# A change to a kernel

A Trainium2 kernel in Tile. Each change is traced through the code before it is run; then its result is given, and at the end why.

## The inputs

From the reference program:

~~~python
D_MODEL = 2048
BATCH = 1
SEQ = 256
DEPTH = 1
MLA_HEADS = 16
Q_LORA_RANK = 512
KV_LORA_RANK = 512
QK_NOPE_DIM = 128
QK_ROPE_DIM = 64
V_HEAD_DIM = 128
ROPE_THETA = 10000.0
Q_BLOCK = 128
SSD_EXPAND = 2
SSD_D_INNER = SSD_EXPAND * D_MODEL
SSD_HEAD_DIM = 64
SSD_HEADS = SSD_D_INNER // SSD_HEAD_DIM
SSD_GROUPS = 8
SSD_STATE = 128
SSD_CONV = 5
SSD_CHUNK = 128
SSD_CONV_DIM = SSD_D_INNER + 2 * SSD_GROUPS * SSD_STATE
FFN_DIM = 5632
FFN_CONV = 3
EPS = 1e-6
IN_WIDTHS = (Q_LORA_RANK, KV_LORA_RANK, QK_ROPE_DIM,
             SSD_D_INNER, SSD_CONV_DIM, SSD_HEADS, SSD_HEADS,
             D_MODEL, D_MODEL)
IN_DIM = sum(IN_WIDTHS)
IN_SPLITS = [int(v) for v in np.cumsum(IN_WIDTHS)[:-1]]
kernel_name = "bidir_hybrid_mla_ssd_convffn"
~~~

The reference program's inputs, by name, type and shape:

~~~text
x: float32 [1, 256, 2048]
positions: int32 [1, 256]
norm_mix_w: float32 [1, 2048]
w_in: float32 [1, 2048, 15552]
q_norm_w: float32 [1, 512]
w_uq: float32 [1, 512, 3072]
kv_norm_w: float32 [1, 512]
w_ukv: float32 [1, 512, 4096]
w_o_attn: float32 [1, 2048, 2048]
ssd_conv_w: float32 [1, 5, 6144]
ssd_conv_b: float32 [1, 6144]
a_log_fwd: float32 [1, 64]
a_log_bwd: float32 [1, 64]
dt_bias_fwd: float32 [1, 64]
dt_bias_bwd: float32 [1, 64]
ssd_d: float32 [1, 64]
ssd_norm_w: float32 [1, 4096]
w_o_ssd: float32 [1, 4096, 2048]
w_out: float32 [1, 2048, 2048]
norm_ffn_w: float32 [1, 2048]
ffn_w_up: float32 [1, 2048, 11264]
ffn_conv_w: float32 [1, 3, 11264]
ffn_conv_b: float32 [1, 11264]
ffn_w_down: float32 [1, 5632, 2048]
norm_final_w: float32 [2048]
~~~

## The kernel

This version passes the check below. Parts that the changes do not touch are left out, as marked.

~~~python
import numpy as np
from contextlib import ExitStack
import concourse.bass as bass
import concourse.tile as tile
from concourse import mybir
from concourse._compat import with_exitstack
F32 = mybir.dt.float32
F32R = mybir.dt.float32r
I32 = mybir.dt.int32
AF = mybir.ActivationFunctionType
ALU = mybir.AluOpType
AX = mybir.AxisListType
P = 128
S = 256
D = 2048
KD = D // P
H_MLA = 16
G = 8
NFF = 44
EPS = 1e-6
QSCALE = (128 + 64) ** -0.5
_VEC = [("nmix", 16), ("qn", 4), ("kvn", 4), ("cw", 240), ("cb", 48), ("dtb", 1), ("alog", 1),
# ... lines 23 to 27 left out
NVEC = _o
C_ID, C_U, C_L, C_INVF, C_SGN = 0, 128, 256, 384, 385
NCONST = 386
TURN = (6.283203125, -1.7821788787841797e-05, 3.968374318722162e-09)
TURN12 = (-0.10137939453125, 2.629893454530935e-05)
TURN22 = (0.21441650390625, 1.3605068146772245e-05)
GS_IN = [(1, 0)] * 6 + [(1, 1), (1, 1)]
class Job:
    def __init__(self, src, nb, mm, evac):
        self.src, self.nb, self.mm, self.evac = src, nb, mm, evac
        self.sides, self.post = [], []
        self.whole = None
        self.quad = False
        self.low = None
        self.mate = False
        self.seven = False
        self.wide = False
        self.late = 0
        self.nh = (nb + 7) // 8
@with_exitstack
def tile_bidir_hybrid_layer(ctx: ExitStack, tc, xT, pos, vec, cst, w_in, w_r, w_v, w_qk, w_oa,
                            w_os, w_out, w_up, w_dn, out, RAWB=3, HB=5, NPG=29, NP1=18):
    nc = tc.nc
    cp = ctx.enter_context(tc.tile_pool(name="cp", bufs=1))
    wp = ctx.enter_context(tc.tile_pool(name="wp", bufs=1))
    pp = ctx.enter_context(tc.tile_pool(name="pp", bufs=1))
    gps = ctx.enter_context(tc.tile_pool(name="gps", bufs=4, space=bass.MemoryType.PSUM))
    sps = ctx.enter_context(tc.tile_pool(name="sps", bufs=4, space=bass.MemoryType.PSUM))
    dr = ctx.enter_context(tc.tile_pool(name="dr", bufs=1, space=bass.MemoryType.DRAM))
    act, dve, pe = nc.scalar, nc.vector, nc.tensor
    def page(shape, dt=F32, name="pg"):
        return pp.tile(shape, dt, tag="pg", bufs=NPG, name=name)
    def p1(shape=(P, S), dt=F32, name="p1"):
        return pp.tile(list(shape), dt, tag="p1", bufs=NP1, name=name)
    def gpsum(shape):
        return gps.tile(shape, F32, tag="g", name="g")
    def spsum(shape):
        return sps.tile(shape, F32, tag="s", name="s")
    def f32(ap):
        return ap.bitcast(F32)
    V = cp.tile([P, NVEC], F32, name="V")
    CT = cp.tile([P, NCONST], F32, name="CT")
    nc.scalar.dma_start(V[:, :16], vec[:, :16])
    xpg = []
    def load_x(q):
        t = page([P, 4, S], name=f"x{q}")
        nc.sync.dma_start(t, xT[:, 4 * q:4 * q + 4, :])
        xpg.append(t)
    ones = cp.tile([P, P], F32, name="ones")
    dve.memset(ones, 1.0)
    epsc = cp.tile([P, 1], F32, name="epsc")
    dve.memset(epsc, EPS)
    def vcol(name, i=0):
        o = VOFF[name] + i
        return V[:, o:o + 1]
    ident, U, L = (CT[:, o:o + P] for o in (C_ID, C_U, C_L))
    jobs = []
    raws = {}
    halves = []
    def load(i):
        if i >= len(jobs) or i in raws:
            return
        j = jobs[i]
        t = wp.tile([P, 16, P], F32, tag="raw", bufs=RAWB, name="raw")
        raws[i] = t
        if i == 0:
            for h in range(2):
                load_x(2 * h)
                nc.sync.dma_start(t[:, 8 * h:8 * h + 8, :], j.src[:, 8 * h:8 * h + 8, :])
                load_x(2 * h + 1)
        elif i == 1:
            for h in range(2):
                nc.sync.dma_start(t[:, 8 * h:8 * h + 8, :], j.src[:, 8 * h:8 * h + 8, :])
        elif j.wide:
            nc.sync.dma_start(t.rearrange("p (m k) c -> p m (k c)", m=8), j.src)
        elif j.quad:
            tq = t.rearrange("p (m k) c -> p m k c", m=4)
            for m, src in enumerate(j.src):
                nc.sync.dma_start(tq[:, m], src)
        else:
            nc.sync.dma_start(t[:, :j.nb, :], j.src)
    hl = {}
    hptr = [0]
    def hilo(wh, wl, v):
        act.activation(wh, v, AF.Copy)
        dve.tensor_sub(wl, v, f32(wh))
# ... lines 114 to 134 left out
    def split_to(n):
        while hptr[0] < min(n, len(halves)):
            i, h, nb = halves[hptr[0]]
            wh = wp.tile([P, 8, P], F32R, tag="wh", bufs=HB, name="wh")
            wl = wp.tile([P, 8, P], F32R, tag="wl", bufs=HB, name="wl")
# ... lines 140 to 157 left out
    def mm3(ps, wH, wL, xH, xL, first, last):
        pe.matmul(ps, lhsT=wH, rhs=xH, start=first, stop=False)
        pe.matmul(ps, lhsT=wH, rhs=xL, start=False, stop=False)
        pe.matmul(ps, lhsT=wL, rhs=xH, start=False, stop=last)
    def dense(src, nb, get, evac, cell=None, k0=0, ktot=None, merge=True, pool=gpsum):
        cell = {} if cell is None else cell
        ktot = nb if ktot is None else ktot
        def mm(h, n, wh, wl, ks=None):
            if k0 == 0 and h == 0 and "ps" not in cell:
                cell["ps"] = pool([P, 2, S] if merge else [P, S])
            ps = cell["ps"]
            for b in range(n) if ks is None else ks:
                k = k0 + 8 * h + b
                x = get(k)
                if merge:
                    pe.matmul(ps, lhsT=wh[:, b, :], rhs=x, start=k == 0, stop=False)
                else:
                    mm3(ps, wh[:, b, :], wl[:, b, :], x[:, 0, :], x[:, 1, :], k == 0, k == ktot - 1)
        def low(h, n, wl):
            for b in range(n):
                k = k0 + 8 * h + b
                pe.matmul(cell["ps"][:, 0, :], lhsT=wl[:, b, :], rhs=get(k)[:, 0, :], start=False,
                          stop=k == ktot - 1)
        def ev():
            if k0 + nb == ktot:
                evac(cell["ps"])
        j = Job(src, nb, mm, ev)
        if merge:
            j.low = low
        jobs.append(j)
        return j
    def quad(src, q, kt, get, evac):
        cell = {}
        def unit(u):
            def mm(h, n, wh, wl):
                if u == 0 and h == 0:
                    cell["ps"] = [gpsum([P, 512]), gpsum([P, 512])]
                wH, wL = (w.rearrange("p (k m) c -> p k (m c)", k=2) for w in (wh, wl))
                for kk in range(2):
                    k = 4 * u + 2 * h + kk
                    x = get(k)
                    for t in range(2):
                        ts = slice(t * P, (t + 1) * P)
                        ps = cell["ps"][t]
                        pe.matmul(ps, lhsT=x[:, 0, ts], rhs=wH[:, kk, :], start=k == 0, stop=False)
                        pe.matmul(ps, lhsT=x[:, 0, ts], rhs=wL[:, kk, :], start=False, stop=False)
                        pe.matmul(ps, lhsT=x[:, 1, ts], rhs=wH[:, kk, :], start=False, stop=k == kt - 1)
            def ev():
                if 4 * u + 4 == kt:
                    for t in range(2):
                        evac(q, t, cell["ps"][t])
            j = Job([src(4 * q + m)[:, 4 * u:4 * u + 4, :] for m in range(4)], 16, mm, ev)
            j.quad = True
            return j
        return [unit(u) for u in range(kt // 4)]
    def halves_sum(ps, o):
        act.activation(o, ps[:, 1, :], AF.Copy)
        dve.tensor_add(o, o, ps[:, 0, :])
    def sum_times(ps, r, o):
        if len(ps.shape) == 2:
            dve.tensor_mul(o, ps, r)
        else:
            halves_sum(ps, o)
            dve.tensor_mul(o, o, r)
    def token_sums(accs):
        ss = [spsum([P, 1]), spsum([P, 1])]
        for i, a in enumerate(accs):
            for c in range(2):
                pe.matmul(ss[c], lhsT=a[:, c * P:(c + 1) * P], rhs=ones[:, :1], start=i == 0,
                          stop=i == len(accs) - 1)
        return ss
    def rsqrt_tok(ss, n):
        r = cp.tile([P, 2], F32, tag="rt", bufs=3, name="rtok")
        for c in range(2):
            act.activation(r[:, c:c + 1], ss[c], AF.Sqrt, scale=1.0 / n, bias=epsc)
        dve.reciprocal(r, r)
        return r
    def diag(r):
        dg = p1((P, 2, P), name="dg")
        for c in range(2):
            dve.tensor_scalar(dg[:, c, :], ident, r[:, c:c + 1], None, ALU.mult)
        return dg
    def spread(dg):
        ps = spsum([P, S])
        for c in range(2):
            pe.matmul(ps[:, c * P:(c + 1) * P], lhsT=ones, rhs=dg[:, c, :], start=True, stop=True)
        return ps
    def rsqrt_of(accs, n, name):
        ps = spread(diag(rsqrt_tok(token_sums(accs), n)))
        r = p1(name=name)
        act.activation(r, ps, AF.Copy)
        return r
    nHL, xHL, r_x, xw = {}, {}, {}, {}
    def emit_xw(q):
        xw[q] = page([P, 4, S], name="xw")
        for k in range(4):
            dve.tensor_scalar(xw[q][:, k, :], xpg[q][:, k, :], vcol("nmix", 4 * q + k), None, ALU.mult)
    def emit_split(q, st):
        for b in range(2):
            t = page([P, 2, 2, S], F32R, name="xHL")
            v = xw[q][:, 2 * b:2 * b + 2, :]
            act.activation(t[:, 0], v, AF.Copy)
            dve.tensor_sub(t[:, 1], v, f32(t[:, 0]))
            st[2 * q + b] = t
    def emit_xsq():
        acc = page([P, 4, S], name="xacc")
        act.activation(acc, xpg[0], AF.Square)
        for q in range(1, 4):
            sq = page([P, 4, S], name="xsq")
            act.activation(sq, xpg[q], AF.Square)
            dve.tensor_add(acc, acc, sq)
        dve.tensor_add(acc[:, 0:2, :], acc[:, 0:2, :], acc[:, 2:4, :])
        r_x["acc"] = acc
    def emit_xr():
        acc = r_x.pop("acc")
        r_x["t"] = rsqrt_tok(token_sums([acc[:, 0, :], acc[:, 1, :]]), D)
        r_x["d"] = diag(r_x["t"])
    def emit_xr2():
        ps = spread(r_x.pop("d"))
        r_x["r"] = p1(name="r_x")
        act.activation(r_x["r"], ps, AF.Copy)
    def emit_n(q):
        dve.tensor_mul(xw[q], xw[q], r_x["r"].unsqueeze(1).broadcast_to([P, 4, S]))
        emit_split(q, nHL)
    def pair(st, k):
        return st[k // 2][:, :, k % 2, :]
    rot = {}
    rotD = dr.tile([32, 3, S], F32, name="rotD")
    def rope_tables():
# ... lines 287 to 294 left out
        MAGIC = 12582912.0
        def rounded(dst, src, scale):
            yield dve.tensor_scalar(dst, src, scale, MAGIC, ALU.mult, ALU.add)
            yield dve.tensor_scalar(dst, dst, MAGIC, None, ALU.subtract)
        def add_scaled(dst, src, c):
            yield dve.scalar_tensor_tensor(dst, src, c, dst, ALU.mult, ALU.add)
        def less_turns():
            yield from rounded(k, a, float(np.float32(1.0 / (2 * np.pi))))
            for c in TURN:
                yield from add_scaled(a, k, -c)
# ... lines 305 to 316 left out
        yield from less_turns()
        yield from add_scaled(a, t, 2 * float(np.pi))
        yield from less_turns()
        lim = float(np.nextafter(np.float32(np.pi), np.float32(0)))
        yield dve.tensor_scalar(a, a, lim, -lim, ALU.min, ALU.max)
        act.activation(sinT, a, AF.Sin)
        act.activation(nsinT, a, AF.Sin, scale=-1.0)
        yield act.activation(cosT, a, AF.Sin, scale=0.5)
        yield dve.tensor_mul(cosT, cosT, cosT)
        yield dve.tensor_scalar(cosT, cosT, -2.0, 1.0, ALU.mult, ALU.add)
# ... lines 327 to 333 left out
    def swapped(q, nb):
        sw = page([P, nb, S], name="sw")
        for i in range(4):
            o = 32 * (i ^ 1)
            nc.gpsimd.dma_start(sw[o:o + 32], q[32 * i:32 * i + 32])
        return sw
    def rotate(q, sw, nb):
        dve.tensor_mul(sw, sw, rot["s"].unsqueeze(1).broadcast_to([P, nb, S]))
        dve.tensor_mul(q, q, rot["c"].unsqueeze(1).broadcast_to([P, nb, S]))
        dve.tensor_add(q, q, sw)
    lat = {}
    def lat_evac(which, m):
        def ev(ps):
            if m == 0:
                lat[which] = page([P, 4, S], name=which)
                lat[which + "s"] = p1(name=which + "s")
            sq = lat[which + "s"] if m == 0 else p1(name="sq1")
            o = lat[which][:, m, :]
            if len(ps.shape) == 2:
                act.activation(o, ps, AF.Copy)
            else:
                halves_sum(ps, o)
            act.activation(sq, o, AF.Square)
            if m:
                dve.tensor_add(lat[which + "s"], lat[which + "s"], sq)
        return ev
    def lat_norm(which):
        u = cp.tile([P, 2], F32, tag="rt", bufs=3, name="u")
        ss = token_sums([lat[which + "s"]])
        for c in range(2):
            dve.tensor_mul(u[:, c:c + 1], ss[c], r_x["t"][:, c:c + 1])
        dve.tensor_mul(u, u, r_x["t"])
        v = rsqrt_tok([u[:, c:c + 1] for c in range(2)], 512)
        dve.tensor_mul(v, v, r_x["t"])
        lat[which + "v"] = v
    def lat_diag(which):
        lat[which + "d"] = diag(lat[which + "v"])
    def lat_norm2(which, wname):
        ps = spread(lat.pop(which + "d"))
        r = p1(name="r_" + which)
        act.activation(r, ps, AF.Copy)
        t = lat[which]
        for k in range(4):
            dve.scalar_tensor_tensor(t[:, k, :], t[:, k, :], vcol(wname, k), r, ALU.mult, ALU.mult)
        hi, lo = page([P, 4, S], F32R, name="latH"), page([P, 4, S], F32R, name="latL")
        act.activation(hi, t, AF.Copy)
        dve.tensor_sub(lo, t, f32(hi))
        lat[which + "HL"] = (hi, lo)
# ... lines 382 to 384 left out
    nacs = cp.tile([P, 2, 64], F32, name="nacs")
    wsuf = cp.tile([P, 2, 64], F32, name="wsuf")
    nea = cp.tile([P, 1], F32, name="nea")
    acsD = dr.tile([2, P, P], F32, name="acsD")
    def dt_evac(ps):
        v = p1(name="dtv")
        act.activation(v, ps[:, 1, :], AF.Identity, bias=vcol("dtb"))
        dve.tensor_add(v, v, ps[:, 0, :])
        dts["v"] = v
    def dt_softplus():
        v = dts["v"]
        tc.keep_in_program_order(act.activation(nea, vcol("alog"), AF.Exp))
        e, t, t2, o = p1(name="e"), p1(name="t"), p1(name="t2"), p1(name="o")
        tc.keep_in_program_order(act.activation(e, v, AF.Abs))
        act.activation(e, e, AF.Exp, scale=-1.0)
        dve.tensor_scalar(t, e, 2.0, None, ALU.add)
        dve.reciprocal(t, t)
# ... lines 402 to 414 left out
    def dt_tokens():
        ps = spsum([P, 2, S])
        for i, nm in enumerate(("dt", "a")):
            for c in range(2):
                pe.transpose(ps[:, i, c * P:(c + 1) * P], dts[nm][:, c * P:(c + 1) * P], ident)
        at = p1((P, 2, P), name="atok")
        act.activation(dtok, ps[:, 0, :].rearrange("p (c h) -> p c h", c=2), AF.Copy)
        act.activation(at, ps[:, 1, :].rearrange("p (c h) -> p c h", c=2), AF.Copy)
        dts["at"] = at
    def dt_cumsum():
        at = dts["at"]
# ... lines 426 to 431 left out
        act.activation(acs, ps, AF.Copy)
        act.activation(nacs, ps[:, :, :64], AF.Copy, scale=-1.0)
        w = p1((P, 2, 64), name="w")
        for c in range(2):
# ... lines 436 to 441 left out
    def dt_rows():
        ps = spsum([P, 2, P])
        for c in range(2):
            pe.transpose(ps[:, c, :], acs[:, c, :], ident)
        row = p1((P, 2, P), name="row")
        act.activation(row, ps, AF.Copy)
        for c in range(2):
            nc.sync.dma_start(acsD[c], row[:, c, :])
    qk, vv, rp, oT = {}, {}, {}, {}
    kr = {}
    def kr_evac(ps):
        t = p1((P, 1, S), name="krf")
        halves_sum(ps, t[:, 0, :])
        dts["krf"] = (t, swapped(t, 1))
    def kr_rope():
        t, sw = dts["krf"]
        rotate(t, sw, 1)
        kr["h"] = p1(dt=F32R, name="krH")
        act.activation(kr["h"], t[:, 0, :], AF.Copy)
        for b in range(2):
            z = kr[b] = p1(dt=F32R, name="krL")
            r, o = slice(64 * b, 64 * b + 64), slice(64 - 64 * b, 128 - 64 * b)
            dve.memset(f32(z[o]), 0.0)
            dve.tensor_sub(z[r], t[r, 0, :], f32(kr["h"][r]))
    def r_job(i):
        hi, lo = lat["qHL"]
        cell = {}
        def mm(h, n, wh, wl):
            ps = gpsum([P, 2, S])
            cell[h] = ps
            for b in range(2):
                for k in range(4):
                    mm3(ps[:, b, :], wh[:, 4 * b + k, :], wl[:, 4 * b + k, :], hi[:, k, :], lo[:, k, :],
                        k == 0, k == 3)
            t = page([P, 2, S], name="rf")
            act.activation(t, ps, AF.Copy)
            cell["f", h] = (t, swapped(t, 2))
        def ev():
            pass
        def ro():
            for h in range(2):
                q, sw = cell["f", h]
                rotate(q, sw, 2)
                t = page([P, 2, 2, S], F32R, name="rp")
                for j in range(2):
                    s0, s1 = slice(64 * j, 64 * j + 64), slice(64 - 64 * j, 128 - 64 * j)
                    act.activation(t[s0, j], q[s0], AF.Copy)
                    dve.tensor_sub(t[s1, j], q[s0], f32(t[s0, j]))
                rp[2 * i + h] = t
        j = Job(w_r[i], 16, mm, ev)
        jobs.append(j)
        return j, ro
    def v_job(i):
        hi, lo = lat["kvHL"]
        cell = {}
        def mm(h, n, wh, wl):
            if h == 0:
                cell["ps"] = [gpsum([P, 512]), gpsum([P, 512])]
            wH = wh.rearrange("p (k b) m -> p k (b m)", k=2)
            wL = wl.rearrange("p (k b) m -> p k (b m)", k=2)
            for t in range(2):
                ts = slice(t * P, (t + 1) * P)
                for kk in range(2):
                    k = 2 * h + kk
                    ps = cell["ps"][t]
                    pe.matmul(ps, lhsT=hi[:, k, ts], rhs=wH[:, kk, :], start=k == 0, stop=False)
                    pe.matmul(ps, lhsT=hi[:, k, ts], rhs=wL[:, kk, :], start=False, stop=False)
                    pe.matmul(ps, lhsT=lo[:, k, ts], rhs=wH[:, kk, :], start=False, stop=k == 3)
        def ev():
            vh, vl = page([P, 2, 512], F32R, name="vh"), page([P, 2, 512], F32R, name="vl")
            for t in range(2):
                act.activation(vh[:, t, :], cell["ps"][t], AF.Copy)
                dve.tensor_sub(vl[:, t, :], cell["ps"][t], f32(vh[:, t, :]))
            vv[i] = (vh, vl)
        j = Job(w_v[i], 16, mm, ev)
        jobs.append(j)
        return j
    def qk_job(i):
        def mm(h, n, wh, wl):
            hi, lo = lat["qHL" if h == 0 else "kvHL"]
            ps = gpsum([P, 2, S])
            for b in range(2):
                for k in range(4):
                    mm3(ps[:, b, :], wh[:, 4 * b + k, :], wl[:, 4 * b + k, :], hi[:, k, :], lo[:, k, :],
                        k == 0, k == 3)
            t = page([P, 2, 2, S], F32R, name="qk")
            act.activation(t[:, 0], ps, AF.Copy)
            dve.tensor_sub(t[:, 1], ps, f32(t[:, 0]))
            qk[i, h] = t
        j = Job(w_qk[i], 16, mm, lambda: None)
        jobs.append(j)
        return j
    att = {}
    def att1(h):
# ... lines 536 to 545 left out
        m = cp.tile([P, 6], F32, tag="sm", bufs=4, name="sm")
# ... lines 547 to 549 left out
        for c in range(2):
            act.activation(p[:, c, :], ps[:, c, :], AF.Exp, bias=m[:, c:c + 1], scale=QSCALE,
                           accum_out=m[:, 2 + c:3 + c])
        dve.reciprocal(m[:, 4:6], m[:, 2:4])
# ... lines 554 to 556 left out
    def att2(h):
        p = att.pop(h)
        ps = spsum([P, 2, S])
        for kb in range(2):
            for c in range(2):
                pe.transpose(ps[:, kb, c * P:(c + 1) * P], p[:, c, kb * P:(kb + 1) * P], ident)
        t = page([P, 2, 2, S], F32R, name="pT")
        act.activation(t[:, 0], ps, AF.Copy)
        dve.tensor_sub(t[:, 1], ps, f32(t[:, 0]))
        att[h, "T"] = t
    def att3(h):
        t = att.pop((h, "T"))
        vh, vl = vv[h // 4]
        d = slice((h % 4) * P, (h % 4) * P + P)
        ps = spsum([P, S])
        for kb in range(2):
            mm3(ps, vh[:, kb, d], vl[:, kb, d], t[:, 0, kb, :], t[:, 1, kb, :], kb == 0, kb == 1)
        if h % 2 == 0:
            oT[h // 2] = page([P, 2, 2, S], F32R, name="oT")
        o = oT[h // 2]
        act.activation(o[:, 0, h % 2, :], ps, AF.Copy)
        dve.tensor_sub(o[:, 1, h % 2, :], ps, f32(o[:, 0, h % 2, :]))
    ta, ts_ = {}, {}
    def gate_evac(store):
        def ev(q, t, ps):
            if t == 0:
                store[q] = page([P, 2, 512], name="gate")
            act.activation(store[q][:, t, :], ps, AF.Tanh, scale=0.5)
        return ev
    mixD = dr.tile([4, P, 2, 512], F32, name="mixD")
    def oa_evac(q, t, ps):
        g = ta[q]
        dve.scalar_tensor_tensor(g[:, t, :], g[:, t, :], 1.0, ps, ALU.add, ALU.mult)
        if t == 1:
            nc.sync.dma_start(mixD[q], g)
# ... lines 592 to 596 left out
    def conv5(ps, cb, o):
        u = p1(name="cu")
        halves_sum(ps, u)
        act.activation(o, u, AF.Identity, scale=vcol("cw", 2 * 48 + cb), bias=vcol("cb", cb))
        for k, a, b in ((0, slice(2, S), slice(0, S - 2)), (1, slice(1, S), slice(0, S - 1)),
                        (3, slice(0, S - 1), slice(1, S)), (4, slice(0, S - 2), slice(2, S))):
            dve.scalar_tensor_tensor(o[:, a], u[:, b], vcol("cw", k * 48 + cb), o[:, a], ALU.mult, ALU.add)
        act.activation(o, o, AF.Silu)
    def bc_evac(g, which):
        def ev(ps):
            o = p1(name="bcf")
            conv5(ps, (32 if which == "B" else 40) + g, o)
            hi, lo = p1(dt=F32R, name="bcH"), p1(dt=F32R, name="bcL")
            act.activation(hi, o, AF.Copy)
            dve.tensor_sub(lo, o, f32(hi))
            setattr(grp[g], which, (hi, lo))
        return ev
    def x_evac(g, j):
        def ev(ps):
            if j == 0:
                grp[g].x = page([P, 4, S], name="xs")
            conv5(ps, 4 * g + j, grp[g].x[:, j, :])
        return ev
    def z_evac(g, j):
        def ev(ps):
            if j == 0:
                grp[g].z = page([P, 4, S], name="sz")
            z = grp[g].z[:, j, :]
            halves_sum(ps, z)
            act.activation(z, z, AF.Silu)
        return ev
    def ssd_load(g):
        q = grp[g]
        q.F, q.B_ = {}, {}
        for c in range(2):
            for d, st in ((0, q.F), (1, q.B_)):
                st[c] = page([P, 8, P], name="FB")
                r0 = 64 * d + 8 * g
                nc.sync.dma_start(st[c], acsD[c:c + 1, r0:r0 + 8, :].broadcast_to([P, 8, P]))
    def ssd_decay(g, c):
        q = grp[g]
        F, B = q.F[c], q.B_[c]
# ... lines 639 to 643 left out
        for h in range(8):
            i = 8 * g + h
            act.activation(F[:, h, :], F[:, h, :], AF.Identity, bias=nacs[:, c, i:i + 1])
            dve.scalar_tensor_tensor(F[:, h, :], B[:, h, :], acs[:, c, 64 + i:65 + i], F[:, h, :],
                                     ALU.subtract, ALU.min)
# ... lines 649 to 661 left out
    def ssd_p(g, c):
        q = grp[g]
        B = q.B_[c]
        for h in range(8):
            i = 8 * g + h
            act.activation(B[:, h, :], q.cL[:, c, :], AF.Copy, scale=dtok[:, c, 64 + i:65 + i])
            dve.scalar_tensor_tensor(B[:, h, :], q.cU[:, c, :], dtok[:, c, i:i + 1], B[:, h, :],
                                     ALU.mult, ALU.add)
    def ssd_g(g, c):
        q = grp[g]
        dve.tensor_mul(q.F[c], q.F[c], q.B_[c])
# ... lines 673 to 684 left out
    def ssd_y(g):
# ... lines 686 to 688 left out
        def cross(j0):
            px[j0] = spsum([P, 2, S])
            for b in range(2):
                js = slice((j0 + b) * P, (j0 + b + 1) * P)
                for c in range(2):
                    pe.matmul(px[j0][:, b, c * P:(c + 1) * P], lhsT=q.xw[:, 1 - c, js], rhs=q.cX[:, 1 - c, :],
                              start=True, stop=True)
        def own(j0):
            ps[j0] = spsum([P, 2, S])
            for b in range(2):
                for c in range(2):
                    for hh in range(2):
                        h = 2 * (j0 + b) + hh
                        pe.matmul(ps[j0][64 * hh:64 * hh + 64, b, c * P:(c + 1) * P],
                                  lhsT=q.xt[:, c, h * 64:h * 64 + 64], rhs=q.F[c][:, h, :], start=True, stop=True)
# ... lines 704 to 707 left out
        for j0 in (0, 2):
# ... lines 709 to 711 left out
            for b in range(2):
                dve.scalar_tensor_tensor(y[:, b, :], q.x[:, j0 + b, :], vcol("dsk", 4 * g + j0 + b),
                                         ps[j0][:, b, :], ALU.mult, ALU.add)
            dve.tensor_add(y, y, t)
    def ssd_fin(g, j0):
        y = ypg[g][:, j0:j0 + 2, :]
        dve.tensor_mul(y, y, grp[g].z[:, j0:j0 + 2, :])
        if g == 0 and j0 == 0:
            ssd_ss["a"] = page([P, 2, S], name="ssacc")
            act.activation(ssd_ss["a"], y, AF.Square)
        else:
            sq = page([P, 2, S], name="sq")
            act.activation(sq, y, AF.Square)
            dve.tensor_add(ssd_ss["a"], ssd_ss["a"], sq)
    yHL = {}
    r_ssd = {}
    def ssd_r():
        r_ssd["t"] = rsqrt_tok(token_sums([ssd_ss["a"][:, b, :] for b in range(2)]), 4096)
    def ssd_split(g):
        y = ypg[g]
        for k in range(4):
            act.activation(y[:, k, :], y[:, k, :], AF.Identity, scale=vcol("ssdn", 4 * g + k))
        for b in range(2):
            t = page([P, 2, 2, S], F32R, name="yHL")
            hilo(t[:, 0], t[:, 1], y[:, 2 * b:2 * b + 2, :])
            yHL[2 * g + b] = t
    def sums_of(w, e, o):
        t0, t1 = slice(0, P), slice(P, S)
        W1, R, N4, N2 = w
        dve.tensor_sub(W1, e[..., t1], o[..., t1])
        dve.tensor_sub(R, e[..., t1], e[..., t0])
        dve.tensor_sub(N2, e[..., t0], W1)
        dve.tensor_sub(N4, o[..., t0], N2)
    yS = {}
    def ssd_sums(g):
        y = ypg[g]
        w = page([P, 4, 2, P], name="ysum")
        sums_of([w[:, i] for i in range(4)], y[:, 0::2, :], y[:, 1::2, :])
        hi, lo = page([P, 4, 2, P], F32R, name="ySh"), page([P, 4, 2, P], F32R, name="ySl")
        hilo(hi, lo, w)
        for b in range(2):
            yS[2 * g + b] = hi[:, :, b, :], lo[:, :, b, :]
    SEVEN = ((("M1", "A11"), ("M2", "A12")), (("M5", "W1"), ("M7", "R")), (("M3", "N4"), ("M6", "N2")),
             (("M4", "A22"),))
    def seven_left(pr, st, nm):
        if nm in ("A11", "A12", "A22"):
            k, t = int(nm[2]) - 1, int(nm[1]) - 1
            return [pr[:, i, k, t * P:(t + 1) * P] for i in range(2)]
        i = ("W1", "R", "N4", "N2").index(nm)
        return [a[:, i, :] for a in st]
    def os_run(n, order, cap):
        M, left, res = {}, {}, {}
        for kp, sv in order:
            for nm, c in ([(nm, 1) for hh in SEVEN for nm, _ in hh] if sv
                          else [(nm, 2) for nm in ("M2", "M3", "M4", "P22")]):
                left[nm] = left.get(nm, 0) + 3 * c
        total = dict(left)
        sevens_left = [sum(sv for _, sv in order)]
        def add(nm, aH, aL, bH, bL):
            if nm not in M:
                M[nm] = spsum([P, 512]) if nm in ("M1", "M5", "M6", "M7") else gpsum([P, 512])
            for x, w in ((aH, bH), (aH, bL), (aL, bH)):
                pe.matmul(M[nm], lhsT=x, rhs=w, start=left[nm] == total[nm], stop=left[nm] == 1)
                left[nm] -= 1
        def inner():
            c, v = page([P, 2, 512], name="m15"), page([P, 2, 512], name="vx")
            m1, m5, V, X = c[:, 0, :], c[:, 1, :], v[:, 0, :], v[:, 1, :]
            act.activation(m1, M["M1"], AF.Copy)
            act.activation(m5, M["M5"], AF.Copy)
            dve.tensor_sub(V, M["M6"], m1)
            dve.tensor_add(X, M["M7"], V)
            dve.tensor_add(V, V, m5)
            dve.tensor_add(m5, X, m5)
            res.update({(0, 0): m1, (1, 0): X, (0, 1): V, (1, 1): m5})
        def outer(h):
            for t, nm in ((0, ("M2", "M3")[h]), (1, ("M4", "P22")[h])):
                o = res[t, h]
                dve.tensor_tensor(o, M[nm], o, ALU.subtract if nm == "M4" else ALU.add)
            cap(n, h, res)
        def unit(i, kp, sv):
            def mm(h, nb, wh, wl):
                if sv:
                    for a, (nm, lf) in enumerate(SEVEN[h]):
                        aH, aL = seven_left(yHL[kp], yS[kp], lf)
                        add(nm, aH, aL, *(w[:, 4 * a:4 * a + 4, :].rearrange("p m c -> p (m c)")
                                          for w in (wh, wl)))
                else:
                    wH, wL = (w.rearrange("p (k m) c -> p k (m c)", k=2) for w in (wh, wl))
                    for k in range(2):
                        for t, nm in ((0, ("M2", "M3")[h]), (1, ("M4", "P22")[h])):
                            aH, aL = (yHL[kp][:, j, k, t * P:(t + 1) * P] for j in range(2))
                            add(nm, aH, aL, wH[:, k, :], wL[:, k, :])
                    if i == len(order) - 1:
                        outer(h)
            def ev():
                if sv:
                    sevens_left[0] -= 1
                    if sevens_left[0] == 0:
                        inner()
            kh, kk = kp // 8, 2 * kp % 16
            j = Job(w_os[8 * n:8 * n + 8, kh, :, kk:kk + 2, :].rearrange("m p k c -> p m (k c)"), 16, mm, ev)
            j.wide, j.seven = True, sv
            if sv:
                j.nh = 4
            return j
        assert not order[-1][1] and not order[0][1]
        return [unit(i, kp, sv) for i, (kp, sv) in enumerate(order)]
    mixS, mixT, mHL = {}, {}, {}
    def mix_load(q):
        mixS[q] = page([P, 2, 512], name="mixS")
        nc.sync.dma_start(mixS[q], mixD[q])
    def mix_in(q, res):
        g = mixT[q] = mixS[q]
        for t in range(2):
            o = res[t, q % 2]
            dve.scalar_tensor_tensor(o, ts_[q][:, t, :], 1.0, o, ALU.add, ALU.mult)
            dve.scalar_tensor_tensor(g[:, t, :], o, r_ssd["t"][:, t:t + 1], g[:, t, :], ALU.mult, ALU.add)
    def mix_channels(q, pool=spsum):
        for i in range(2):
            ps = pool([P, 2, S])
            for b in range(2):
                for t in range(2):
                    m = 2 * i + b
                    pe.transpose(ps[:, b, t * P:(t + 1) * P], mixT[q][:, t, m * P:(m + 1) * P], ident)
            v = mHL[2 * q + i] = page([P, 2, 2, S], F32R, name="mHL")
            act.activation(v[:, 0], ps, AF.Copy)
            dve.tensor_sub(v[:, 1], ps, f32(v[:, 0]))
    hp, hHL = {}, {}
    ssh = p1(name="ssh")
    def x_load(q):
        hp[q] = page([P, 4, S], name="h")
        nc.sync.dma_start(hp[q], xT[:, 4 * q:4 * q + 4, :])
    def sumsq(acc, v, first):
        if first:
            act.activation(acc, v, AF.Square)
        else:
            sq = p1(name="sqh")
            act.activation(sq, v, AF.Square)
            dve.tensor_add(acc, acc, sq)
    def wo_evac(m):
        def ev(ps):
            h = hp[m // 4][:, m % 4, :]
            for b in range(2):
                dve.scalar_tensor_tensor(h, ps[:, b, :], 0.5, h, ALU.mult, ALU.add)
            if m % 2 == 0:
                hHL[m // 2] = page([P, 2, 2, S], F32R, name="hHL")
            hi, lo = hHL[m // 2][:, 0, m % 2, :], hHL[m // 2][:, 1, m % 2, :]
            w = vcol("nffn", m)
            act.activation(hi, h, AF.Identity, scale=w)
            dve.scalar_tensor_tensor(lo, h, w, f32(hi), ALU.mult, ALU.subtract)
            sumsq(ssh, h, m == 0)
        return ev
    r_ffn = {}
    def ffn_r():
        r_ffn["r"] = rsqrt_of([ssh], D, "r_ffn")
    gv, aHL = {}, {}
    def conv3(ps, cb):
        u, o = p1(name="u"), p1(name="uc")
        sum_times(ps, r_ffn["r"], u)
        act.activation(o, u, AF.Identity, scale=vcol("fcw", 88 + cb), bias=vcol("fcb", cb))
        for k, a, b in ((0, slice(1, S), slice(0, S - 1)), (2, slice(0, S - 1), slice(1, S))):
            dve.scalar_tensor_tensor(o[:, a], u[:, b], vcol("fcw", k * 88 + cb), o[:, a], ALU.mult, ALU.add)
        return o
    def gate_ev(m):
        def ev(ps):
            o = conv3(ps, m)
            act.activation(o, o, AF.Silu)
            gv[m] = o
        return ev
    def val_ev(m):
        def ev(ps):
            o = conv3(ps, NFF + m)
            dve.tensor_mul(o, o, gv.pop(m))
            if m % 2 == 0:
                aHL[m // 2] = page([P, 2, 2, S], F32R, name="aHL")
            hi, lo = aHL[m // 2][:, 0, m % 2, :], aHL[m // 2][:, 1, m % 2, :]
            act.activation(hi, o, AF.Copy)
            dve.tensor_sub(lo, o, f32(hi))
            if m % 2 == 0:
                even[0] = o
            elif m // 2 in sevens:
                act_sums(m // 2, even[0], o)
        return ev
    even, aS, tok = {}, {}, {}
    NU = 5
    sevens = {8 * p + u for p in range(2) for u in range(NU)}
    def act_sums(kp, e, o):
        w = page([P, 4, P], name="asum")
        sums_of([w[:, i, :] for i in range(4)], e, o)
        t = page([P, 2, 4, P], F32R, name="aS")
        hilo(t[:, 0], t[:, 1], w)
        aS[kp] = t[:, 0], t[:, 1]
    def seven_jobs(p):
        cell = {}
        def job(u):
            kp = 8 * p + u
            def mm(h, n, wh, wl):
                for i, (nm, a) in enumerate(SEVEN[h]):
                    if u == 0:
                        cell[nm] = spsum([P, 512]) if h < 2 else gpsum([P, 512])
                    aH, aL = seven_left(aHL[kp], aS[kp], a)
                    bH, bL = (w[:, 4 * i:4 * i + 4, :].rearrange("p m c -> p (m c)") for w in (wh, wl))
                    pe.matmul(cell[nm], lhsT=aH, rhs=bH, start=u == 0, stop=False)
                    pe.matmul(cell[nm], lhsT=aH, rhs=bL, start=False, stop=False)
                    pe.matmul(cell[nm], lhsT=aL, rhs=bH, start=False, stop=u == NU - 1)
            def ev():
                if u == NU - 1:
                    seven_evac(p, cell)
            c0 = 2 * kp * P
            j = Job(w_dn[0:8, :, c0:c0 + 2 * P].rearrange("m p c -> p m c"), 16, mm, ev)
            j.seven, j.wide, j.nh = True, True, 4
            return j
        return [job(u) for u in range(NU)]
    def seven_evac(p, M):
        c, v = page([P, 2, 512], name="m15"), page([P, 2, 512], name="vx")
        m1, m5, V, X = c[:, 0, :], c[:, 1, :], v[:, 0, :], v[:, 1, :]
        act.activation(m1, M["M1"], AF.Copy)
        act.activation(m5, M["M5"], AF.Copy)
        if p == 0:
            for t in range(2):
                tok[t] = page([P, 2, 512], name="tok")
        def total(o, a, b, op):
            if p == 0:
                dve.tensor_tensor(o, a, b, op)
            else:
                dve.tensor_add(o, o, a)
                dve.tensor_tensor(o, o, b, op)
        dve.tensor_sub(V, M["M6"], m1)
        dve.tensor_add(X, M["M7"], V)
        dve.tensor_add(V, V, m5)
        total(tok[0][:, 1, :], M["M3"], V, ALU.add)
        total(tok[1][:, 0, :], M["M4"], X, ALU.subtract)
        total(tok[0][:, 0, :], M["M2"], m1, ALU.add)
        if p == 0:
            dve.tensor_add(tok[1][:, 1, :], X, m5)
        else:
            total(tok[1][:, 1, :], X, m5, ALU.add)
    def seven_channels(i):
        ps = spsum([P, 2, S])
        for b in range(2):
            m = 2 * i + b
            for t in range(2):
                pe.transpose(ps[:, b, t * P:(t + 1) * P], tok[t][:, m // 4, (m % 4) * P:(m % 4 + 1) * P], ident)
        h = hp[i // 2][:, 2 * (i % 2):2 * (i % 2) + 2, :]
        dve.tensor_add(h, h, ps)
    ssf = p1(name="ssf")
    fin = {}
    fin_t = cp.tile([P, 1], F32, name="fin_t")
    def dn_evac(m, last):
        def ev(ps):
            h = hp[m // 4][:, m % 4, :]
            if last and m == 15:
                dve.tensor_add(h, h, ps)
            else:
                for b in range(2):
                    dve.tensor_add(h, h, ps[:, b, :])
            if last:
                if m < 15:
                    sumsq(ssf, h, m == 0)
                else:
                    fin["sq"] = p1(name="sqf")
                    act.activation(fin["sq"], h, AF.Square)
                if m == 2:
                    act.activation(fin_t, ssf[:, :1], AF.Sqrt)
                act.activation(h, h, AF.Identity, scale=vcol("nfin", m))
        return ev
    def final():
        r = spread(diag(rsqrt_tok(token_sums([ssf, fin["sq"]]), D)))
        rb = r.unsqueeze(1)
        for q in range(4):
            for k in range(0, 4, 2):
                h = hp[q][:, k:k + 2, :]
                dve.tensor_tensor(h, rb.broadcast_to([P, 2, S]), h, ALU.mult)
                if k or q in (0, 3):
                    a = k if q in (0, 3) else 0
                    eng = nc.sync if (q + k // 2) % 2 else nc.scalar
                    eng.dma_start(out[:, 4 * q + a:4 * q + k + 2, :], hp[q][:, a:k + 2, :])
    win_i = [0]
    GS_AT = [10 + 16]
    gs_blocks = []
    for g in range(G):
        for f, n in ((0, 6), (1, 4)):
            GS_AT[0] += n
            gs_blocks += [GS_AT[0] + i for i in range(GS_IN[g][f])]
            GS_AT[0] += GS_IN[g][f]
    gs_blocks += [GS_AT[0] + i for i in range(16 - len(gs_blocks))]
    gate_blocks = set(range(10, 26)) | set(gs_blocks)
    def win(evac, st=nHL, merge=True):
        while win_i[0] in gate_blocks:
            win_i[0] += 1
        j = dense(w_in[win_i[0]], 16, lambda k: pair(st, k), evac, merge=merge)
        win_i[0] += 1
        return j
    late = []
    def at(slot, fn, *a):
        late.append((slot, lambda: fn(*a)))
    for m in range(4):
        win(lat_evac("q", m), xHL, m > 0)
# ... lines 1010 to 1025 left out
    def rope_steps(n):
        for _ in range(n):
            next(steps, None)
# ... lines 1029 to 1035 left out
    ga = [0]
    ga_units = [u for q in range(4) for u in quad(lambda m: w_in[10 + m], q, 16, lambda k: pair(nHL, k),
                                                  gate_evac(ta))]
    gs_units = [u for q in range(4) for u in quad(lambda m: w_in[gs_blocks[m]], q, 16, lambda k: pair(nHL, k),
                                                  gate_evac(ts_))]
    def ga_job():
        jobs.append(ga_units[ga[0]])
        ga[0] += 1
    def defer(maker, src, i):
        cell = {}
        def mm(*a):
            if "j" not in cell:
                n = len(jobs)
                r = maker(i)
                cell["j"] = r
                del jobs[n:]
            j = cell["j"][0] if isinstance(cell["j"], tuple) else cell["j"]
            j.mm(*a)
        def ev():
            j = cell["j"][0] if isinstance(cell["j"], tuple) else cell["j"]
            j.evac()
        jobs.append(Job(src[i], 16, mm, ev))
        return cell
    def R(i):
        s = len(jobs)
        c = defer(r_job, w_r, i)
        at(s + (2 if i else 4), lambda: c["j"][1]())
    def Vj(i):
        defer(v_job, w_v, i)
    def QK(i):
        s = len(jobs)
        defer(qk_job, w_qk, i)
        for b in range(2):
            at(s + 2 + b, att1, 2 * i + b)
            at(s + 3 + b, att2, 2 * i + b)
            at(s + 4 + b, att3, 2 * i + b)
    for it in "g R0 g g g V0 QK0 g QK1 V1 QK2 g QK3 V2 R1 g QK4 g QK5 V3 QK6 g QK7 g g g g g".split():
        if it == "g":
            ga_job()
        elif it[0] == "R":
            R(int(it[1]))
        elif it[0] == "V":
            Vj(int(it[1]))
        else:
            QK(int(it[2]))
    for q in range(4):
        for u in quad(lambda m: w_oa[m], q, 16, lambda k: pair(oT, k), oa_evac):
            jobs.append(u)
            if ga[0] < 16:
                ga_job()
    gs = [0]
    def gate_s(n):
        for _ in range(n):
            jobs.append(gs_units[gs[0]])
            gs[0] += 1
    for g in range(G):
        b = len(jobs)
        win(bc_evac(g, "B"))
        win(bc_evac(g, "C"))
# ... lines 1095 to 1097 left out
        for j in range(4):
            win(z_evac(g, j))
        gate_s(1)
        e, f = len(jobs) - b, 1
        at(b - 3, ssd_load, g)
        at(b + 0, ssd_decay, g, 0)
        at(b + 3, ssd_decay, g, 1)
        at(b + 4, ssd_cb, g)
        at(b + 5, ssd_p, g, 0)
        at(b + 6, ssd_g, g, 0)
        at(b + 7 + f, ssd_p, g, 1)
        at(b + 8 + f, ssd_g, g, 1)
        at(b + 8 + f, ssd_xt, g)
        at(b + e + 1, ssd_y, g)
        at(b + e + 2, ssd_fin, g, 0)
        at(b + e + 3, ssd_fin, g, 2)
    b = len(jobs)
    for g in range(G):
        at(b - 2 + g, ssd_split, g)
    runs = "0 1 2 3 4 5 8 S10 9 S11 6 S14 7 S15 12 13", "0 1 2 3 S6 4 S7 5 S10 8 S11 9 S14 12 S15 13"
    runs = [[(int(w.lstrip("S")), w[0] == "S") for w in r.split()] for r in runs]
    done = {}
    def cap(n, h, res):
        done[n] = res
        if n == 1:
            mix_in(2 + h, res)
    for g, i in ((5, 4), (7, 7), (3, 11)):
        at(b + i, ssd_sums, g)
    for n in range(2):
        assert sorted(kp for kp, _ in runs[n]) == list(range(16))
        jobs += os_run(n, runs[n], cap)
    at(b + 17, ssd_r)
    for q in range(2):
        at(b + 17 + q, mix_load, q)
        at(b + 18 + q, lambda q: mix_in(q, done[0]), q)
        at(b + 19 + q, mix_channels, q)
        at(b + 25 + q, mix_load, 2 + q)
    b = len(jobs)
    cells = [{} for _ in range(4)]
    for h in range(2):
        for m in range(4):
            dense(w_out[m][:, 8 * h:8 * h + 8, :], 8, lambda k: pair(mHL, k), wo_evac(m), cells[m], 8 * h, 16,
                  pool=spsum)
    for q in range(2):
        at(b + 2 + 2 * q, mix_channels, 2 + q, gpsum)
    for m in range(4, 16):
        dense(w_out[m], 16, lambda k: pair(mHL, k), wo_evac(m))
    for q in range(4):
        at(b + max(4 * q, 0), x_load, q)
    b = len(jobs)
    parts = ((0, 16), (16, 32), (32, 44))
    turns = [b]
    def down(pi, m, k0, k1):
        return dense(w_dn[m][:, k0 * P:k1 * P].rearrange("p (k m) -> p k m", m=P), k1 - k0,
                     lambda k: pair(aHL, k0 + k), dn_evac(m, pi == 2), merge=not (pi == 2 and m == 15))
    for pi, (m0, m1) in enumerate(parts):
        for m in range(m0, m1):
            dense(w_up[2 * m], 16, lambda k: pair(hHL, k), gate_ev(m)).mate = True
            dense(w_up[2 * m + 1], 16, lambda k: pair(hHL, k), val_ev(m))
        turns.append(len(jobs))
        if pi == 2:
            for m in range(16):
                down(pi, m, m0, m1).mate = m % 2 == 0 and m < 14
            continue
        units = seven_jobs(pi)
        km = m0 + 2 * NU
        down(pi, 8, m0, m1).mate = True
        down(pi, 9, m0, m1)
        for m in range(10, 15):
            if units:
                jobs.append(units.pop(0))
            down(pi, m, m0, m1)
        assert not units
        down(pi, 15, m0, m1).mate = True
        for m in range(8):
            down(pi, m, km, m1).mate = m % 2 == 1 and m < 7
        if pi:
            for i in range(4):
                at(len(jobs) - 4 + i, seven_channels, i)
    jobs[b].post.append(ffn_r)
    for i in turns:
        jobs[i].late = 1
    assert all(i in gate_blocks for i in range(win_i[0], w_in.shape[0])) and gs[0] == ga[0] == 16
    for s, fn in late:
        jobs[s].sides.append(fn)
    base = []
    def first_slab():
        ps = gpsum([P, S])
        for k in range(16):
            pe.matmul(ps, lhsT=raws[0][:, k, :], rhs=xw[k // 4][:, k % 4, :], start=k == 0, stop=k == 15)
        return ps
    jobs[0].whole = first_slab
    for i, j in enumerate(jobs):
        base.append(len(halves))
        if j.whole:
            continue
        for h in range(j.nh):
            halves.append((i, h, min(8, j.nb - 8 * h) if j.nb > 8 * h else 8))
    for i in range(RAWB):
        load(i)
    nc.sync.dma_start(CT, cst)
    nc.sync.dma_start(V[:, 16:], vec[:, 16:])
    warm = spsum([P, P])
    for i in range(13):
        pe.matmul(warm, lhsT=ones, rhs=ones, start=True, stop=True)
    with tc.manual_schedule():
        emit_xw(0)
        emit_xw(1)
        emit_split(0, xHL)
# ... lines 1207 to 1213 left out
    def ahead(i, n):
        for q in range(i, halves[min(n + HB - 1, len(halves) - 1)][0] + 1):
            load(q)
        split_to(n + HB)
    def high(i, late=0):
        j, lows, left = jobs[i], [], []
        for h in range(j.nh):
# ... lines 1221 to 1225 left out
            if late and last:
                j.mm(h, nb, wh, wl, range(nb - late))
                left.append(lambda: j.mm(h, nb, wh, wl, range(nb - late, nb)))
            else:
                j.mm(h, nb, wh, wl)
            if j.low:
                lows.append((h, n, wl))
        return (lows, left[0]) if late else lows
    def rest(i, lows):
        j = jobs[i]
        for h, n, w in lows:
            ahead(i, n)
            j.low(h, halves[n][2], w)
        raws.pop(i, None)
        for fn in j.post:
            fn()
        j.evac()
    def sides(i):
        load(i + RAWB - 1)
        for fn in jobs[i].sides:
            fn()
    i = 0
    while i < len(jobs):
        j = jobs[i]
        first = base[i]
# ... lines 1251 to 1272 left out
def _blocks(w, cols):
    w = w[:, cols]
    k, n = w.shape
    return w.reshape(k // P, P, n // P, P).transpose(2, 1, 0, 3)
def _layout(inp):
# ... lines 1278 to 1281 left out
    def cols(v, n):
        return v.reshape(n, P).transpose(1, 0)
# ... lines 1284 to 1319 left out
    a["w_oa"] = _blocks(inp["w_o_attn"][0], every)
    a["w_os"] = _blocks(inp["w_o_ssd"][0], every).reshape(16, P, 2, 16, P).transpose(0, 2, 1, 3, 4)
    a["w_out"] = _blocks(inp["w_out"][0], every)
    up_ = np.stack([r(5632).reshape(NFF, P), 5632 + r(5632).reshape(NFF, P)], axis=1).reshape(-1)
    a["w_up"] = _blocks(inp["ffn_w_up"][0], up_)
    a["w_dn"] = _blocks(inp["ffn_w_down"][0], every).reshape(16, P, NFF * P)
    return a
_NAMES = ["xT", "pos", "vec", "cst", "w_in", "w_r", "w_v", "w_qk", "w_oa", "w_os", "w_out", "w_up", "w_dn"]
def kernel(**inputs):
# ... lines 1329 to 1333 left out
    for name in _NAMES:
        a = np.ascontiguousarray(lay[name])
        arrays[f"in_{name}"] = a
        args.append(nc.dram_tensor(f"in_{name}", a.shape, mybir.dt.from_np(a.dtype), kind="ExternalInput").ap())
    args.append(nc.dram_tensor("out_0", (P, KD, S), F32, kind="ExternalOutput").ap())
# ... lines 1339 to 1343 left out
~~~

## The check

Each version is built for the chip and then run in the instruction-level simulator with its race detector on. The run must end, and the outputs must be finite and agree with the reference within bounds. A version can fail by a data race, a semaphore race, a deadlock, NaN or inf, wrong values, a read of memory that it has not written, or a refusal by the build. The simulator fills memory that was never written with NaN and refuses most reads of bytes that still belong to an earlier tile. Tile gives a tile its slot at its first write; tiles of one tag take their slots in the order in which the code first writes them, while other ready work may be reordered; a deadlock over slots is found when the kernel is built. The race detector takes semaphore waits and drains, with what follows from them, as order. Queue order serves between TensorE's matmuls and transposes, except in the row-tile case below; on another engine it does not order a compute instruction's write after an earlier compute instruction's read, whatever the distance. It also counts as data races, when nothing orders them, two engines on one PSUM bank and 32-partition quadrant, reads included; two matmuls from different row tiles of one tiling mode into one bank and quadrant; and two Pool instructions in which different Q7 cores both read or both write the same 16 partitions, the cores being counted from each operand's start partition. A wait on an engine's compute instruction covers its earlier compute instructions. Most reads of SBUF or PSUM bytes last written under another tensor's name are refused, padding included.

## Change 1, to the kernel above

~~~diff
--- before.py
+++ after.py
@@ -759,7 +759,7 @@
             return [pr[:, i, k, t * P:(t + 1) * P] for i in range(2)]
         i = ("W1", "R", "N4", "N2").index(nm)
         return [a[:, i, :] for a in st]
-    def os_run(n, order, cap):
+    def mixed_run(n, order, src, st, sm, cap):
         M, left, res = {}, {}, {}
         for kp, sv in order:
             for nm, c in ([(nm, 1) for hh in SEVEN for nm, _ in hh] if sv
@@ -792,14 +792,14 @@
             def mm(h, nb, wh, wl):
                 if sv:
                     for a, (nm, lf) in enumerate(SEVEN[h]):
-                        aH, aL = seven_left(yHL[kp], yS[kp], lf)
+                        aH, aL = seven_left(st[kp], sm[kp], lf)
                         add(nm, aH, aL, *(w[:, 4 * a:4 * a + 4, :].rearrange("p m c -> p (m c)")
                                           for w in (wh, wl)))
                 else:
                     wH, wL = (w.rearrange("p (k m) c -> p k (m c)", k=2) for w in (wh, wl))
                     for k in range(2):
                         for t, nm in ((0, ("M2", "M3")[h]), (1, ("M4", "P22")[h])):
-                            aH, aL = (yHL[kp][:, j, k, t * P:(t + 1) * P] for j in range(2))
+                            aH, aL = (st[kp][:, j, k, t * P:(t + 1) * P] for j in range(2))
                             add(nm, aH, aL, wH[:, k, :], wL[:, k, :])
                     if i == len(order) - 1:
                         outer(h)
@@ -808,8 +808,7 @@
                     sevens_left[0] -= 1
                     if sevens_left[0] == 0:
                         inner()
-            kh, kk = kp // 8, 2 * kp % 16
-            j = Job(w_os[8 * n:8 * n + 8, kh, :, kk:kk + 2, :].rearrange("m p k c -> p m (k c)"), 16, mm, ev)
+            j = Job(src(8 * n, 2 * kp), 16, mm, ev)
             j.wide, j.seven = True, sv
             if sv:
                 j.nh = 4
@@ -890,17 +889,17 @@
             if m % 2 == 0:
                 even[0] = o
             elif m // 2 in sevens:
-                act_sums(m // 2, even[0], o)
+                act_sums(aS, m // 2, even[0], o)
         return ev
     even, aS, tok = {}, {}, {}
     NU = 5
-    sevens = {8 * p + u for p in range(2) for u in range(NU)}
-    def act_sums(kp, e, o):
+    sevens = {8 * p + u for p in range(2) for u in range(NU)} | {17, 19}
+    def act_sums(st, kp, e, o):
         w = page([P, 4, P], name="asum")
         sums_of([w[:, i, :] for i in range(4)], e, o)
         t = page([P, 2, 4, P], F32R, name="aS")
         hilo(t[:, 0], t[:, 1], w)
-        aS[kp] = t[:, 0], t[:, 1]
+        st[kp] = t[:, 0], t[:, 1]
     def seven_jobs(p):
         cell = {}
         def job(u):
@@ -954,9 +953,25 @@
                 pe.transpose(ps[:, b, t * P:(t + 1) * P], tok[t][:, m // 4, (m % 4) * P:(m % 4 + 1) * P], ident)
         h = hp[i // 2][:, 2 * (i % 2):2 * (i % 2) + 2, :]
         dve.tensor_add(h, h, ps)
+        for b in range(2):
+            fin_block(2 * i + b, h[:, b, :])
+    def tok_add(n, h, res):
+        for t in range(2):
+            o = tok[t][:, h, :]
+            dve.tensor_add(o, o, res[t, h])
     ssf = p1(name="ssf")
     fin = {}
     fin_t = cp.tile([P, 1], F32, name="fin_t")
+    def fin_block(m, h):
+        if m < 15:
+            sumsq(ssf, h, not fin)
+            fin["n"] = 1
+        else:
+            fin["sq"] = p1(name="sqf")
+            act.activation(fin["sq"], h, AF.Square)
+        if m == 8:
+            act.activation(fin_t, ssf[:, :1], AF.Sqrt)
+        act.activation(h, h, AF.Identity, scale=vcol("nfin", m))
     def dn_evac(m, last):
         def ev(ps):
             h = hp[m // 4][:, m % 4, :]
@@ -966,14 +981,7 @@
                 for b in range(2):
                     dve.tensor_add(h, h, ps[:, b, :])
             if last:
-                if m < 15:
-                    sumsq(ssf, h, m == 0)
-                else:
-                    fin["sq"] = p1(name="sqf")
-                    act.activation(fin["sq"], h, AF.Square)
-                if m == 2:
-                    act.activation(fin_t, ssf[:, :1], AF.Sqrt)
-                act.activation(h, h, AF.Identity, scale=vcol("nfin", m))
+                fin_block(m, h)
         return ev
     def final():
         r = spread(diag(rsqrt_tok(token_sums([ssf, fin["sq"]]), D)))
@@ -1125,7 +1133,8 @@
         at(b + i, ssd_sums, g)
     for n in range(2):
         assert sorted(kp for kp, _ in runs[n]) == list(range(16))
-        jobs += os_run(n, runs[n], cap)
+        jobs += mixed_run(n, runs[n], lambda m, k: w_os[m:m + 8, k // 16, :, k % 16:k % 16 + 2, :].rearrange(
+            "m p k c -> p m (k c)"), yHL, yS, cap)
     at(b + 17, ssd_r)
     for q in range(2):
         at(b + 17 + q, mix_load, q)
@@ -1156,7 +1165,12 @@
             dense(w_up[2 * m + 1], 16, lambda k: pair(hHL, k), val_ev(m))
         turns.append(len(jobs))
         if pi == 2:
-            for m in range(16):
+            order = [(int(w.lstrip("S")), w[0] == "S") for w in "16 S17 18 S19 20 21".split()]
+            jobs += mixed_run(0, order, lambda m, k: w_dn[m:m + 8, :, k * P:k * P + 2 * P].rearrange("m p c -> p m c"),
+                              aHL, aS, tok_add)
+            for i in range(4):
+                at(len(jobs) + (2 * i + 3) // 2, seven_channels, i)
+            for m in range(8, 16):
                 down(pi, m, m0, m1).mate = m % 2 == 0 and m < 14
             continue
         units = seven_jobs(pi)
@@ -1171,9 +1185,6 @@
         down(pi, 15, m0, m1).mate = True
         for m in range(8):
             down(pi, m, km, m1).mate = m % 2 == 1 and m < 7
-        if pi:
-            for i in range(4):
-                at(len(jobs) - 4 + i, seven_channels, i)
     jobs[b].post.append(ffn_r)
     for i in turns:
         jobs[i].late = 1
~~~

### Trace

1. The hunks, in order.
 - `os_run` becomes `mixed_run(n, order, src, st, sm, cap)`. Its left operands become `st[kp]` and `sm[kp]`, and the weight slice becomes `src(8 * n, 2 * kp)`.
 - `act_sums` takes the store as an argument; `sevens` gains 17 and 19, so tag "pg" gets two more `aS` and two more `asum` tiles.
 - `seven_channels` ends in two `fin_block` calls. `tok_add` adds `res[t, h]` into `tok`.
 - `fin_block` takes over the tail of `dn_evac`: `ssf`, `fin`, `fin_t`, tag "p1".
 - The SSD call passes a lambda over `w_os`.
 - Part 2 replaces `down` for m 0..7 by a six-unit mixed run, and moves `seven_channels` from the end of part 1 to slots after that run.

2. Does the SSD run keep its source? Old: `kh, kk = kp // 8, 2 * kp % 16`. New, with k = 2·kp: `k // 16` and `k % 16`. kp=0 gives (0, 0); kp=9 gives k=18, so (1, 2); kp=15 gives (1, 14). These are the old values. `yHL`, `yS` and `cap` are passed through, so the SSD side is the same program.

3. Weight source for the FFN run. n=0 and kp=16..21 give m=0 and k=32..42. `w_dn[m:m + 8, :, k * P:k * P + 2 * P]` has shape [8, 128, 256], and becomes [128, 8, 256] after the rearrange. The last slice ends at 44·128, the row's width. `load` writes it into `"p (m k) c -> p m (k c)"` with m=8, also [128, 8, 256]. `seven_jobs` used this same slice form, and the w_os slice has the same final shape, so wide seven and wide plain jobs both meet a known layout. The splitting lines themselves are left out.

4. Left operands: who writes them? `val_ev` writes `aHL[m // 2]` for m=32..43, so kp 16..21 exist. For m=35, `m // 2` = 17 is in `sevens`, and `act_sums(aS, 17, even[0], o)` uses `even[0]` from m=34. For m=39, kp 19 pairs m=38 with 39. The pieces are `t[:, 0], t[:, 1]`, each [128, 4, 128] in F32R, and `seven_left` takes `a[:, i, :]`: [128, 128]. `pr[:, i, k, ...]` on `aHL` [128, 2, 2, 256] is also [128, 128]. All up jobs stand before the mixed units.

5. Accumulation counts, by hand. Order is 16, S17, 18, S19, 20, 21: four plain and two seven units. M2, M3 and M4 total 4·6 + 2·3 = 30; P22 totals 24; M1, M5, M6 and M7 total 6 each.
 - Unit 16, h=0: M2 and M4 start. h=1: M3 and P22 start.
 - S17: h=0 starts M1 and adds 3 to M2; h=1 starts M5 and M7; h=2 adds to M3 and starts M6; h=3 adds to M4.
 - S19 closes M1, M5, M7 and M6 with `left[nm] == 1`.
 - Unit 21 closes M2 and M4 at h=0, M3 and P22 at h=1.
 Each tile is [128, 512] fp32, one whole 2 KiB bank. The Trainium skill (PSUM) says that a starting matmul clears the written bits of its bank across the quadrants written; with one group per bank no other group loses its bits.

6. Could the PSUM tags deadlock? M2, M4, M3 and P22 fill the four "g" slots; M1, M5, M7 and M6 fill the four "s" slots. Between units 16 and 21, is a ninth bank asked for? The printed sides at these jobs are none: the first is at `len(jobs) + (2 * i + 3) // 2`, evaluated after the run was appended, so +1, +2, +3, +4 past the index of down 8: jobs of m=9, 10, 11, 12. `inner` reads the "s" banks out at S19's evacuation. `outer(0)` frees M2 and M4, and `outer(1)` frees M3 and P22, before down 8 asks for a bank.

7. Result algebra. `inner` leaves m1, X, V and X+m5 in `res`. `outer` makes M2+m1, M4−X, M3+V and P22+X+m5. `seven_evac` puts M2+m1 in `tok[0][:, 0]`, M3+V in `tok[0][:, 1]`, M4−X in `tok[1][:, 0]` and X+m5 in `tok[1][:, 1]`. `tok_add` adds `res[t, h]` to `tok[t][:, h, :]`, with the same places and signs. For h=0, only column 0 is touched in `cap`, after `outer(0)`'s own loop has written it; `inner` ran two units earlier.

8. Does every contribution to blocks 0..7 arrive once, before scaling? Parts 0 and 1 add kp 8p..8p+4 through `tok` and the rest through `down(pi, m, km, m1)`. Part 2 adds all six pairs through `tok`. `seven_channels(i)` covers m=2i and 2i+1 for i=0..3, adds into `hp`, then calls `fin_block`, whose last act scales by `nfin`. No later `down` writes m<8. Blocks 8..15 get their part 2 term from `down(pi, m, m0, m1)`. The sum is complete.

9. `fin` state. Which `fin_block` runs first, m=8 or m=0, depends on loop lines left out. `sumsq(ssf, h, not fin)` makes whichever is first write `ssf`, and `fin["n"] = 1` makes the rest below 15 add. The m=8 `Sqrt` reads `ssf` after its own `sumsq`. The last channel side is at m=12's job, before m=15 sets `fin["sq"]`, so `final` sums all blocks.

10. Space in "pg" (29 slots). Part 2's ups hold hp 4, hHL 8, tok 2, aHL up to 6, aS 2 and asum 1: 23. During the mixed run hHL is gone, and m15 and vx add 2. Part 1 already held up to 28 (hp 4, hHL 8, aHL 8, aS 5, tok 2, asum 1). No slot cycle follows.

11. Ordering of the moved reads. `tok` is written by DVE, transposed by TensorE, and the bank added by DVE; then ScalarE squares and scales `h`. All go through tiles with tracked accesses, and Tile puts a wait on each cross-engine pair, the ScalarE overwrite after the DVE reads included. `final` reads `hp` last.

12. `for i in turns: jobs[i].late = 1` now marks unit 16, since `turns.append(len(jobs))` precedes the run. Its `mm(h, nb, wh, wl)` has no fifth parameter, while `high` under `late` passes `range(nb - late)`. Is `high` reached with late for it? Before, each late job (`w_up[0]`, down 8 twice, down 0) also had `mate`; unit 16 has not. The call sits in left-out main loop lines. `high` returns `lows` for a later second pass, which suits mates. The printed lines do not show a late call for an unmated job; this stays the open risk, and would end as a build-time error.

13. Weighing. Counts, banks, signs, sources and final sums close. The riskiest new access is `tok_add`'s read-modify-write of `tok` before the transposes; it is closed by the call `cap(n, h, res)` in the last unit and by the slots after the run. The remaining doubt is the `late` mark on unit 16. A pass is forecast.

Verdict before the run: it passes the check (chance of passing: 79 in 100).

### Result

The version passed the check. It also gave the right result on a Trainium2 chip.

## Why change 1 passed

A near version read memory that it had not written, or went out of bounds:

~~~text
RuntimeError: Attempt to read data for sbuf tensor ssf_88 (id: 16) accessed memory that's potentially conflicting with
  - u_17779 (line 61, id: 2398)
~~~

From that version to this one:

~~~diff
--- before.py
+++ after.py
@@ -965,5 +965,6 @@
     def fin_block(m, h):
         if m < 15:
-            sumsq(ssf, h, m == 0)
+            sumsq(ssf, h, not fin)
+            fin["n"] = 1
         else:
             fin["sq"] = p1(name="sqf")
~~~

The easiest place to break is the first touch of `ssf`. Before the change, `for m in range(16)` ran the last downs from block 0, so `sumsq(ssf, h, m == 0)` began with a write.

Now blocks 0 to 7 reach `fin_block` through `seven_channels`. Its slots, `len(jobs) + (2 * i + 3) // 2`, fall on the jobs of m = 9, 10, 11 and 12, while block 8 is the first down. Block 0 need no longer come first.

The near version kept `m == 0`. Its message shows a read of `ssf_88` meeting bytes of `u_17779`. Both names come from tag "p1"; the `u` is likely `conv3`'s. The reader is likely `dve.tensor_add(acc, acc, sq)` in `sumsq`, called for block 8, which took a slot and added to old contents. By the code, block 0's later `Square` into `ssf` would overwrite that sum, so the squares added before it would be lost from the final sum (not run).

The rule comes from the stated check and the message: an accumulator's first access must be a pure write. `sumsq(ssf, h, not fin)` followed by `fin["n"] = 1` makes whichever block comes first do the `Square` into `ssf`, and all others below 15 add. `fin["sq"]` is set only at m = 15, after the channel slots, so it does not disturb the flag.

The trace in hindsight. Step 9 decided it: it left open whether block 8 or block 0 comes first and showed that `not fin` serves both. The near run settles that an add came before block 0's write. Step 13 ranked `tok_add` as the riskiest access, although step 9 held the real risk. The pass also settles step 12's doubt about `late` on unit 16, which rested on left-out loop lines, and step 3's left-out splitting lines.

To carry over. When a change moves some blocks of an accumulation to another place in the order, check that the "first" flag follows the actual first call and not a fixed block index, so that the accumulator is written before it is read.
